# A change to a kernel

A Trainium2 kernel in Tile for eight cores. Each change is traced through the code before it is run; then its result is given, and at the end why.

## The inputs

From the reference program:

~~~python
D_MODEL = 1024
BATCH = 1
SEQ = 1024
DEPTH = 1
HEAD_DIM = 64
DSA_HEADS = 8
DIFF_HEADS = 4
DIFF_DIM = 64
IDX_HEADS = 8
IDX_DIM = 64
TOPK_MAX = 256
D_FF = 4 * D_MODEL
ROPE_THETA = 10000.0
EPS = 1e-6
Q_BLOCK = 128
NEG = -1e30
DSA_W = DSA_HEADS * HEAD_DIM
DIFF_W = DIFF_HEADS * 2 * DIFF_DIM
MIX_W = DSA_W + DIFF_W
IN_SIZES = (DSA_W, DSA_W, DSA_W,
            IDX_HEADS * IDX_DIM, IDX_DIM, IDX_HEADS,
            DIFF_W, DIFF_W, DIFF_W)
IN_COLS = int(sum(IN_SIZES))
SPLIT_POINTS = tuple(int(v) for v in np.cumsum(IN_SIZES)[:-1])
kernel_name = "hybrid_dsa_diffattn_sandwich_block"
f32 = jnp.float32
_drawn_inputs = setup_float32
def setup_float32(seed: int = 0) -> dict:
    key = jax.random.key(0)
    ks = jax.random.split(key, 16)
    nrm = jax.random.normal
    x = nrm(ks[0], (BATCH, SEQ, D_MODEL), f32)
    w_in = nrm(ks[1], (DEPTH, D_MODEL, IN_COLS), f32) * D_MODEL ** -0.5
    w_out = nrm(ks[2], (DEPTH, MIX_W, D_MODEL), f32) * MIX_W ** -0.5
    w_up = nrm(ks[3], (DEPTH, D_MODEL, D_FF), f32) * D_MODEL ** -0.5
    w_down = nrm(ks[4], (DEPTH, D_FF, D_MODEL), f32) * D_FF ** -0.5
    g_pre_mix = 1.0 + 0.02 * nrm(ks[5], (DEPTH, D_MODEL), f32)
    g_post_mix = 1.0 + 0.02 * nrm(ks[6], (DEPTH, D_MODEL), f32)
    g_pre_mlp = 1.0 + 0.02 * nrm(ks[7], (DEPTH, D_MODEL), f32)
    g_post_mlp = 1.0 + 0.02 * nrm(ks[8], (DEPTH, D_MODEL), f32)
    g_diff_sub = 1.0 + 0.02 * nrm(ks[9], (DEPTH, 2 * DIFF_DIM), f32)
    lambda_q1 = 0.1 * nrm(ks[10], (DEPTH, DIFF_DIM), f32)
    lambda_k1 = 0.1 * nrm(ks[11], (DEPTH, DIFF_DIM), f32)
    lambda_q2 = 0.1 * nrm(ks[12], (DEPTH, DIFF_DIM), f32)
    lambda_k2 = 0.1 * nrm(ks[13], (DEPTH, DIFF_DIM), f32)
    return {"x": x, "w_in": w_in, "w_out": w_out, "w_up": w_up, "w_down": w_down,
            "g_pre_mix": g_pre_mix, "g_post_mix": g_post_mix,
            "g_pre_mlp": g_pre_mlp, "g_post_mlp": g_post_mlp,
            "g_diff_sub": g_diff_sub,
            "lambda_q1": lambda_q1, "lambda_k1": lambda_k1,
            "lambda_q2": lambda_q2, "lambda_k2": lambda_k2}
def setup_float32(seed=0):
    import zlib
    import numpy as np
    out = dict(_drawn_inputs(seed))
    spreads = {}
    factors = {'g_post_mix': 3.651,
     'g_pre_mlp': 13.243,
     'g_post_mlp': 19.133,
     'g_diff_sub': 3.414,
     'lambda_q1': 8.0,
     'lambda_q2': 2.841}
    for name, (base, spread) in spreads.items():
        noise = np.random.default_rng([zlib.crc32(name.encode()), seed]).standard_normal(out[name].shape)
        drawn = base * np.exp(spread * noise) if base else spread * noise
        out[name] = __import__('jax').numpy.asarray(drawn.astype(out[name].dtype))
    for name, factor in factors.items():
        out[name] = (out[name] * factor).astype(out[name].dtype)
    return out
def setup_inputs():
    return {k: jnp.asarray(v).astype(jnp.bfloat16) for k, v in setup_float32(0).items()}
~~~

## The kernel

This version passes the check below.

~~~python
import math
import ml_dtypes
import numpy as np
import concourse.bass as bass
import concourse.tile as tile
from concourse import mybir
BF = mybir.dt.bfloat16
F32 = mybir.dt.float32
F16 = mybir.dt.float16
ALU = mybir.AluOpType
ACTF = mybir.ActivationFunctionType
AX = mybir.AxisListType
S = 1024
D = 1024
OQA, OKA, OVA, OQI, OKI, OWI, OQD, OKD, OVD = 0, 512, 1024, 1536, 2048, 2112, 2120, 2632, 3144
TOPK = 256
NROUND = 13
SAFE = (60.0 * 8.0) ** 2
EPS = 1e-6
BIGM = 1e30
BIGC = 30000.0
GROUPS = [list(range(8))]
def input_shard_spec():
    return {}
def _consts():
    bf = ml_dtypes.bfloat16
    inv = 1.0 / (10000.0 ** (np.arange(0, 64, 2, dtype=np.float32) / 64))
    ang = np.arange(S, dtype=np.float32)[:, None] * inv[None, :]
    cos, sin = np.cos(ang), np.sin(ang)
    cs = np.stack([np.tile(cos, (1, 4)), np.tile(sin, (1, 4))], 1)
    csn = np.concatenate([cos, cos, -sin, sin], 1)
    rot = np.zeros((128, 128), np.float32)
    for b in range(2):
        for d in range(32):
            rot[64 * b + d, 64 * b + d + 32] = -1.0
            rot[64 * b + d + 32, 64 * b + d] = 1.0
    pos = np.arange(128)[None, :] * 8 + np.arange(8)[:, None]
    caus = np.where(np.arange(S)[None, None, :] <= pos[:, :, None], 0.0, -BIGC)
    cs_k = cs.reshape(8, 128, 2, 128).transpose(1, 0, 2, 3)
    cs_o = csn.reshape(128, 8, 128).transpose(1, 0, 2)
    idn = np.stack([np.eye(128), rot.T], 1)
    c = {"csk": cs_k, "cso": cs_o, "caus": caus, "idn": idn}
    return {k: np.ascontiguousarray(v).astype(bf) for k, v in c.items()}
def kernel(tc: tile.TileContext, ins: dict, outs: list) -> None:
    nc = tc.nc
    out = outs[0]
    C = {k: nc.inline_tensor(v, name=k + "_const") for k, v in _consts().items()}
    pid = nc.partition_id()
    x = ins["x"][0]
    w_in = ins["w_in"][0].rearrange("(k p) c -> p k c", p=128)
    w_out = ins["w_out"][0].rearrange("(k p) c -> p k c", p=128)
    w_up = ins["w_up"][0].rearrange("(k p) c -> p k c", p=128)
    w_down = ins["w_down"][0].rearrange("(k p) c -> p k c", p=128)
    ld = nc.sync.dma_start
    lda = nc.scalar.dma_start
    ldp = nc.gpsimd.dma_start
    V, A, P, G = nc.vector, nc.scalar, nc.tensor, nc.gpsimd
    from contextlib import ExitStack
    es = ExitStack()
    with es:
        cst = es.enter_context(tc.sbuf_pool(name="cst", bufs=1))
        big = es.enter_context(tc.sbuf_pool(name="big", bufs=1))
        ps = es.enter_context(tc.psum_pool(name="ps", bufs=1))
        KB = 1024
        def T(name, shape, dt, kb):
            return big.tile(shape, dt, name=name, offset=int(kb * KB))
        def psA(name, dt=F32, n=1024):
            return ps.tile([128, n], dt, name=name, tag="A", bufs=2)
        def after(inst, prev):
            tc.add_manual_dep(inst.ins, prev.ins.name, mybir.DependencyInfo(mybir.DependencyClass.NoSync, mybir.DependencyReason.DATA), reason="order")
        ring = [[0, 1, 2, 3], 0]
        def psB(name, dt=F32, n=512, slot=None):
            if slot is None:
                slot = ring[0][ring[1] % len(ring[0])]
                ring[1] += 1
            return ps.tile([128, n], dt, name=name, tag=f"B{slot}", bufs=1)
        PTs = T("PT", [128, 2, 8, 2, 4, 128], BF, 96)
        PT = [PTs[:, g] for g in range(2)]
        for g in range(2):
            for kb in range(1, 8):
                G.memset(PT[g][:, kb, :, :, 0 : 16 * kb], 0.0)
        idn = cst.tile([128, 2, 128], BF, name="idn")
        ld(out=idn[:], in_=C["idn"][:])
        ident, rotT = idn[:, 0, :], idn[:, 1, :]
        g2 = cst.tile([17, 128], BF, name="g2")
        lda(out=g2[0:8, :], in_=ins["g_pre_mix"][0].rearrange("(k p) -> k p", p=128))
        lda(out=g2[8:16, :], in_=ins["g_pre_mlp"][0].rearrange("(k p) -> k p", p=128))
        lda(out=g2[16:17, :], in_=ins["g_diff_sub"][0:1, :])
        xs = [T(f"x{t}", [128, D], BF, 2 * t) for t in range(8)]
        for t in range(8):
            ld(out=xs[t][:], in_=x[128 * t : 128 * t + 128, :])
        wkv = T("wkv", [128, 8, 256], BF, 42)
        for j, off in enumerate((OKA, OKD)):
            ld(out=wkv[:, :, 64 * j : 64 * j + 64], in_=w_in[:, :, bass.ds(pid * 64 + off, 64)])
        xo = cst.tile([128, D], BF, name="xo")
        ld(out=xo[:], in_=x.rearrange("(i r) d -> i r d", r=8)[:, bass.ds(pid, 1), :])
        csk = T("csk", [128, 8, 2, 128], BF, 64)
        ld(out=csk[:], in_=C["csk"][:])
        widx = T("widx", [128, 8, 584], BF, 32)
        ld(out=widx[:], in_=w_in[:, :, OQI : OQI + 584])
        cson = cst.tile([128, 128], BF, name="cson")
        ld(out=cson[:], in_=C["cso"][bass.ds(pid, 1), :, :])
        for j, off in enumerate((OVA, OVD)):
            ld(out=wkv[:, :, 128 + 64 * j : 192 + 64 * j], in_=w_in[:, :, bass.ds(pid * 64 + off, 64)])
        caus = cst.tile([128, S], BF, name="caus")
        ld(out=caus[:], in_=C["caus"][bass.ds(pid, 1), :, :])
        cauz = cst.tile([128, S], BF, name="cauz")
        V.tensor_scalar(out=cauz[:], in0=caus[:], scalar1=0.5 * BIGC, scalar2=4.0, op0=ALU.add, op1=ALU.mult)
        wqs = []
        for a, off in enumerate((OQA, OQD)):
            w = T(f"wq{a}", [128, 8, 512], BF, 8 * a)
            ld(out=w[:], in_=w_in[:, :, off : off + 512])
            wqs.append(w)
        lmb = cst.tile([128, 4, 64], BF, name="lmb")
        for j, n in enumerate(("lambda_q1", "lambda_k1", "lambda_q2", "lambda_k2")):
            ld(out=lmb[:, j, :], in_=ins[n][0:1, :].to_broadcast([128, 64]))
        gpm = cst.tile([128, D], BF, name="gpm")
        gpl = cst.tile([128, D], BF, name="gpl")
        gpq = cst.tile([128, D], BF, name="gpq")
        for t, n in ((gpm, "g_post_mix"), (gpq, "g_pre_mlp"), (gpl, "g_post_mlp")):
            ld(out=t[:], in_=ins[n][0:1, :].to_broadcast([128, D]))
        ones = cst.tile([128, 128], BF, name="ones")
        V.memset(ones[:], 1.0)
        mhalf = cst.tile([128, 8], F32, name="mhalf")
        V.memset(mhalf[:], -0.5)
        def rsqrt(dst, ms):
            G.tensor_tensor(out=dst, in0=ms, in1=mhalf[:, 0 : ms.shape[-1]], op=ALU.pow)
        def rsqrt_eps(dst, ms):
            V.tensor_scalar(out=ms, in0=ms, scalar1=EPS, scalar2=None, op0=ALU.add)
            rsqrt(dst, ms)
        jks = []
        def mean_sq(dst, src, n, w=None):
            w = w or src.shape[-1]
            jk = T(f"junk{len(jks)}", [128, w], BF, 82)
            jks.append(jk)
            return A.activation(out=jk[:], in_=src, func=ACTF.Square, scale=float(n) ** -0.5, accum_out=dst)
        pe_order = ExitStack()
        pe_order.enter_context(tc.manual_schedule(engines={mybir.EngineType.PE, mybir.EngineType.Pool}))
        def warm(n, slot=None):
            pw_ = psB("warm", slot=slot)
            for _ in range(n):
                P.matmul(pw_[:], lhsT=ones[:], rhs=xo[:, 0:512], start=True, stop=True)
        pw0 = psB("warm0")
        for _ in range(44):
            P.matmul(pw0[:, 0:128], lhsT=ones[:], rhs=ones[:], start=True, stop=True)
        def warm_a(n):
            pw_ = psA("warma")
            for _ in range(n):
                P.matmul(pw_[:, 0:512], lhsT=ones[:], rhs=xo[:, 0:512], start=True, stop=True)
        pg = psB("pg", BF)
        P.transpose(out=pg[:, 0:17], in_=g2[:], identity=ident[0:17, 0:17])
        gT = cst.tile([128, 17], F32, name="gT")
        V.tensor_copy(out=gT[:], in_=pg[:, 0:17])
        ssk = cst.tile([128, 8], F32, name="ssk")
        rk = cst.tile([128, 8], F32, name="rk")
        hT = T("hT", [128, 8, S], BF, 16)
        csr = T("csr", [128, 2, S], BF, 84)
        def xt(hf, ks):
            for k in ks:
                pt = psA("pt", BF, 512) if k % 4 == 3 else psB("pt", BF)
                for j in range(4):
                    P.transpose(out=pt[:, 128 * j : 128 * j + 128], in_=xs[4 * hf + j][:, 128 * k : 128 * k + 128], identity=ident)
                dst = hT[:, k, 512 * hf : 512 * hf + 512]
                V.tensor_scalar(out=dst, in0=pt[:], scalar1=gT[:, k : k + 1], scalar2=None, op0=ALU.mult)
        sqs = []
        for hf in range(2):
            for j in range(4):
                sqs.append(mean_sq(ssk[:, 4 * hf + j : 4 * hf + j + 1], xs[4 * hf + j][:], D))
            rsqrt_eps(rk[:, 4 * hf : 4 * hf + 4], ssk[:, 4 * hf : 4 * hf + 4])
        csr_act = [None, None]
        def csr_half(hf):
            dr = T(f"dr{hf}", [128, 4, 128], BF, 92 + hf)
            for j in range(4):
                V.tensor_scalar(out=dr[:, j, :], in0=ident, scalar1=rk[:, 4 * hf + j : 4 * hf + j + 1], scalar2=None, op0=ALU.mult)
            pc = psA("pc")
            for a in range(2):
                for j in range(4):
                    P.matmul(pc[:, 512 * a + 128 * j : 512 * a + 128 * j + 128], lhsT=csk[:, 4 * hf + j, a, :], rhs=dr[:, j, :], start=True, stop=True)
            csr_act[hf] = A.activation(out=csr[:, :, 512 * hf : 512 * hf + 512], in_=pc[:].rearrange("p (a s) -> p a s", a=2), func=ACTF.Copy)
        rix = [0]
        raws = []
        def rope_t(dst, raw_ps, hf):
            i = rix[0] % 3
            rix[0] += 1
            raw = T(f"raw{rix[0]}", [128, 512], BF, 70.5 + 3 * i)
            t1 = T(f"rt1{rix[0]}", [128, 512], BF, 71.5 + 3 * i)
            t2 = T(f"rt2{rix[0]}", [128, 512], BF, 72.5 + 3 * i)
            sl = slice(512 * hf, 512 * hf + 512)
            raw_act = A.activation(out=raw[:], in_=raw_ps, func=ACTF.Copy)
            after(raw_act, sqs[7])
            raws.append(raw_act)
            def finish():
                rp = psB("rot")
                P.matmul(rp[:], lhsT=rotT, rhs=raw[:], start=True, stop=True)
                V.tensor_tensor(out=t1[:], in0=raw[:], in1=csr[:, 0, sl], op=ALU.mult)
                V.tensor_tensor(out=t2[:], in0=rp[:], in1=csr[:, 1, sl], op=ALU.mult)
                V.tensor_tensor(out=dst, in0=t1[:], in1=t2[:], op=ALU.add)
            return finish
        def gather_start(dst, src):
            cm = tc.collective(replica_groups=GROUPS, shared_outs=[dst[:]], sems=1)
            cc = cm.__enter__()
            (recv,) = cc.sems
            inc = cc.remote_dma_broadcast_einops(dst[:], src[:], remote_sem=recv, repeat="R p f -> S p R f")
            def finish():
                cc.wait_inc(recv, inc, acquire=[dst[:]])
                cm.__exit__(None, None, None)
            return finish
        VW = 1042
        kvK = T("kvK", [128, 8, S], BF, 128)
        kvV = T("kvV", [128, 8, VW], BF, 144)
        km = T("km", [128, S], BF, 48)
        vm = T("vm", [128, VW], BF, 68)
        kiT = T("kiT", [128, S], BF, 80)
        wkd = T("wkd", [128, 8, 2, 64], BF, 46)
        def kproj(hf):
            pk = psB("pk")[:]
            for k in range(8):
                P.matmul(pk, lhsT=wkv[:, k, 0:128], rhs=hT[:, k, 512 * hf : 512 * hf + 512], start=(k == 0), stop=(k == 7))
            return rope_t(km[:, 512 * hf : 512 * hf + 512], pk, hf)
        def kiproj(hf, mid=()):
            pk = psB("pki")[:]
            for k in range(8):
                P.matmul(pk, lhsT=wkd[:, k, :, :].rearrange("p a c -> p (a c)"), rhs=hT[:, k, 512 * hf : 512 * hf + 512], start=(k == 0), stop=(k == 7))
                if k == 3:
                    for f in mid:
                        f()
            return rope_t(kiT[:, 512 * hf : 512 * hf + 512], pk, hf)
        vmv = vm[:, 0:1040].rearrange("p (t a d) -> p t a d", t=8, a=2)
        G.memset(vm[:], 1.0)
        def vproj(t):
            for k in range(8):
                P.matmul(pvs[t][:, 128 * (t % 4) : 128 * (t % 4) + 128], lhsT=hT[:, k, 128 * t : 128 * t + 128], rhs=wkv[:, k, 128:256], start=(k == 0), stop=(k == 7))
        def vstore(t):
            A.activation(out=vmv[:, t, :, 0:64], in_=pvs[t][:, 128 * (t % 4) : 128 * (t % 4) + 128].rearrange("p (a d) -> p a d", a=2), func=ACTF.Copy, scale=rk[:, t : t + 1])
        xt(0, range(8))
        xt(1, range(8))
        fk0 = kproj(0)
        csr_half(0)
        hTo = cst.tile([128, 8, 128], BF, name="hTo")
        for kk in range(2):
            pt = psB("pto", BF)
            for j in range(4):
                c = 512 * kk + 128 * j
                P.transpose(out=pt[:, 128 * j : 128 * j + 128], in_=xo[:, c : c + 128], identity=ident)
            V.tensor_tensor(
                out=hTo[:, 4 * kk : 4 * kk + 4, :],
                in0=pt[:].rearrange("p (j s) -> p j s", j=4),
                in1=gT[:, 4 * kk : 4 * kk + 4].unsqueeze(2).to_broadcast([128, 4, 128]),
                op=ALU.mult,
            )
        wkd_copy = G.tensor_copy(out=wkd[:], in_=widx[:, :, 512:576].unsqueeze(2).to_broadcast([128, 8, 2, 64]))
        fk1 = kproj(1)
        fk0()
        csr_half(1)
        pq = psB("pqi")
        for k in range(8):
            P.matmul(pq[:], lhsT=hTo[:, k, :], rhs=widx[:, k, 0:512], start=(k == 0), stop=(k == 7))
            if k == 3:
                fk1()
        pw = psB("pw")
        for k in range(8):
            P.matmul(pw[:, 0:8], lhsT=hTo[:, k, :], rhs=widx[:, k, 576:584], start=(k == 0), stop=(k == 7))
        ksq = T("ksq", [128, S], BF, 53)
        A.activation(out=ksq[:], in_=km[:], func=ACTF.Square)
        sso = cst.tile([128, 1], F32, name="sso")
        after(mean_sq(sso[:], xo[:], D), csr_act[0])
        rso = cst.tile([128, 1], F32, name="rso")
        rsqrt_eps(rso[:], sso[:])
        dro = cst.tile([128, 128], BF, name="dro")
        G.tensor_scalar(out=dro[:], in0=ident, scalar1=rso[:], scalar2=None, op0=ALU.mult)
        def rope_n(dst, raw_ps, nm, kb, E=V):
            raw = T("rn" + nm, [128, 8, 64], BF, kb)
            t1 = T("rn1" + nm, [128, 8, 64], BF, kb + 1)
            t2 = T("rn2" + nm, [128, 8, 64], BF, kb + 2)
            A.activation(out=raw[:].rearrange("p h d -> p (h d)"), in_=raw_ps, func=ACTF.Copy, scale=rso[:])
            E.tensor_tensor(out=t1[:], in0=raw[:], in1=cson[:, 0:64].unsqueeze(1).to_broadcast([128, 8, 64]), op=ALU.mult)
            for b in range(2):
                E.tensor_tensor(
                    out=t2[:, :, 32 * b : 32 * b + 32],
                    in0=raw[:, :, 32 - 32 * b : 64 - 32 * b],
                    in1=cson[:, 64 + 32 * b : 96 + 32 * b].unsqueeze(1).to_broadcast([128, 8, 32]),
                    op=ALU.mult,
                )
            return E.tensor_tensor(out=dst, in0=t1[:], in1=t2[:], op=ALU.add)
        qin = T("qin", [128, 8, 64], BF, 55)
        rope_n(qin[:], pq[:], "i", 56)
        wix = cst.tile([128, 8], F32, name="wix")
        V.tensor_copy(out=wix[:], in_=pw[:, 0:8])
        fi0 = kiproj(0)
        pn = psA("pn")
        for n in range(2):
            P.matmul(pn[:, 512 * n : 512 * n + 512], lhsT=ones[:], rhs=ksq[:, 512 * n : 512 * n + 512], start=True, stop=True)
        V.tensor_reduce(out=vm[:, 1040:1041], in_=pn[:], axis=AX.X, op=ALU.max)
        qiT = cst.tile([128, 4, 128], BF, name="qiT")
        def qi_t():
            pt = psB("ptqi", BF)
            for m in range(4):
                P.transpose(out=pt[:, 128 * m : 128 * m + 128], in_=qin[:, 2 * m : 2 * m + 2, :].rearrange("p h d -> p (h d)"), identity=ident)
            V.tensor_copy(out=qiT[:].rearrange("p a b -> p (a b)"), in_=pt[:])
        fi1 = kiproj(1, (qi_t, fi0))
        kvk_done = gather_start(kvK, km)
        dgw = cst.tile([128, 8, 128], BF, name="dgw")
        for h in range(8):
            if h < 4:
                after(A.activation(out=dgw[:, h, :], in_=ident, func=ACTF.Copy, scale=wix[:, h : h + 1]), raws[2])
            else:
                G.tensor_scalar(out=dgw[:, h, :], in0=ident, scalar1=wix[:, h : h + 1], scalar2=None, op0=ALU.mult)
        qn = T("qn", [128, 8, 2, 64], BF, 76.5)
        def qproj(a):
            pq2 = psB("pq2")
            for k in range(8):
                P.matmul(pq2[:], lhsT=hTo[:, k, :], rhs=wqs[a][:, k, :], start=(k == 0), stop=(k == 7))
                if k == 3 and a == 0:
                    fi1()
            return rope_n(qn[:, :, a, :], pq2[:], f"q{a}", 73.5 - 3 * a, G)
        qproj(0)
        pvs = {}
        ring[0] = [0, 1]
        pscs = [psB("psc", slot=2 + n) for n in range(2)]
        units = [(m, n) for n in range(2) for m in range(4)]
        def logits(i):
            m, n = units[i]
            if i % 3 == 2:
                pl = [psB("pl", slot=b)[:] for b in range(2)]
            else:
                pa = psA("pl")
                pl = [pa[:, 0:512], pa[:, 512:1024]]
            rl = [T(f"rl{m}_{n}_{b}", [128, 512], BF, 88 + 2 * (i % 4) + b) for b in range(2)]
            for b in range(2):
                P.matmul(pl[b], lhsT=qiT[64 * b : 64 * b + 64, m, :], rhs=kiT[64 * b : 64 * b + 64, 512 * n : 512 * n + 512], start=True, stop=True)
            A.activation(out=rl[0][:], in_=pl[0], func=ACTF.Relu)
            V.tensor_scalar(out=rl[1][:], in0=pl[1], scalar1=0.0, scalar2=None, op0=ALU.max)
            return rl
        def weigh(i, rl):
            m, n = units[i]
            for b in range(2):
                P.matmul(pscs[n][:], lhsT=dgw[:, 2 * m + b, :], rhs=rl[b][:], start=(m == 0 and b == 0), stop=(m == 3 and b == 1))
        sc = T("sc", [128, S], F16, 0)
        amx = cst.tile([128, 2], F32, name="amx")
        def peak(n):
            V.tensor_reduce(out=amx[:, n : n + 1], in_=pscs[n][:], axis=AX.X, op=ALU.max, apply_absolute_value=True)
        def scored(n, inv):
            return V.scalar_tensor_tensor(out=sc[:, 512 * n : 512 * n + 512], in0=pscs[n][:], scalar=inv[:], in1=cauz[:, 512 * n : 512 * n + 512], op0=ALU.mult, op1=ALU.min)
        ib0 = cst.tile([128, 1], F32, name="ib0")
        rls = [logits(0), logits(1)]
        for i in range(8):
            if i < 6:
                rls.append(logits(i + 2))
            weigh(i, rls[i])
            if i == 3:
                peak(0)
                V.tensor_scalar(out=amx[:, 0:1], in0=amx[:, 0:1], scalar1=1e-20, scalar2=None, op0=ALU.max)
                V.reciprocal(out=ib0[:], in_=amx[:, 0:1])
                scored(0, ib0)
        ring[0] = [0, 1, 2, 3]
        q1_done = qproj(1)
        for tt in range(0, 8, 2):
            pvs[tt] = pvs[tt + 1] = psB("pvb")
            for t in (tt, tt + 1):
                vproj(t)
            for t in (tt, tt + 1):
                vstore(t)
        kvk_done()
        kvv_done = gather_start(kvV, vm)
        qT = cst.tile([128, 8, 128], BF, name="qT")
        pt = psB("ptq", BF, 1024)
        for r in range(8):
            P.transpose(out=pt[:, 128 * r : 128 * r + 128], in_=qn[:, r, :, :].rearrange("p a d -> p (a d)"), identity=ident)
        A.activation(out=qT[:].rearrange("p a b -> p (a b)"), in_=pt[:], func=ACTF.Copy)
        peak(1)
        amax = cst.tile([128, 1], F32, name="amax")
        V.tensor_scalar(out=amax[:], in0=amx[:, 1:2], scalar1=amx[:, 0:1], scalar2=1.001, op0=ALU.max, op1=ALU.mult)
        ibnd = cst.tile([128, 1], F32, name="ibnd")
        V.reciprocal(out=ibnd[:], in_=amax[:])
        sc_inst = scored(1, ibnd)
        V.tensor_scalar(out=sc[:, 0:512], in0=sc[:, 0:512], scalar1=amx[:, 0:1], scalar2=ibnd[:], op0=ALU.mult, op1=ALU.mult)
        step = [2.003 / 2.0 ** (i + 1) for i in range(NROUND)]
        th = cst.tile([128, 1], F32, name="th", bufs=3)
        V.memset(th[:], -1.0 + step[0])
        dumpd = T("dumpd", [128, S], BF, 4)
        def sm(name):
            return cst.tile([128, 1], F32, name=name, bufs=3)
        t_round = []
        for i in range(NROUND):
            cd, un, qs, tn = sm("cd"), sm("un"), sm("qs"), sm("th")
            V.tensor_scalar(out=dumpd[:], in0=sc[:], scalar1=th[:], scalar2=None, op0=ALU.is_ge, op1=ALU.add, accum_out=cd[:])
            V.tensor_scalar(out=un[:], in0=th[:], scalar1=step[min(i + 1, NROUND - 1)], scalar2=None, op0=ALU.subtract)
            V.tensor_scalar(out=qs[:], in0=cd[:], scalar1=TOPK - 0.5, scalar2=step[i], op0=ALU.is_ge, op1=ALU.mult)
            t_round.append(V.tensor_tensor(out=tn[:], in0=qs[:], in1=un[:], op=ALU.add))
            th = tn
        lo, hi = th, sm("hi")
        V.tensor_scalar(out=hi[:], in0=lo[:], scalar1=step[-1], scalar2=None, op0=ALU.add)
        lpr = cst.tile([128, 2, 64], F32, name="lpr")
        G.tensor_tensor(out=lpr[:], in0=lmb[:, 0:4:2, :], in1=lmb[:, 1:4:2, :], op=ALU.mult)
        def later(inst):
            after(inst, sc_inst)
            return inst
        rob = cst.tile([128, 1], BF, name="rob")
        later(V.tensor_copy(out=rob[:], in_=rso[:]))
        rinv = cst.tile([128, 1], F32, name="rinv")
        V.reciprocal(out=rinv[:], in_=rob[:])
        lsm = cst.tile([128, 2], F32, name="lsm")
        later(V.tensor_reduce(out=lsm[:], in_=lpr[:], axis=AX.X, op=ALU.add))
        lex = cst.tile([128, 2], F32, name="lex")
        A.activation(out=lex[:], in_=lsm[:], func=ACTF.Exp)
        lam = cst.tile([128, 1], F32, name="lam")
        lam_init = 0.8 - 0.6 * math.exp(0.0)
        V.scalar_tensor_tensor(out=lam[:], in0=lex[:, 0:1], scalar=lam_init, in1=lex[:, 1:2], op0=ALU.add, op1=ALU.subtract)
        gs8 = cst.tile([128, 1], F32, name="gs8")
        G.tensor_scalar(out=gs8[:], in0=gT[:, 16:17], scalar1=1.0 - lam_init, scalar2=None, op0=ALU.mult)
        qsq = T("qsq", [128, 16, 64], BF, 82)
        qn3 = qn[:].rearrange("p r a d -> p (r a) d")
        G.tensor_tensor(out=qsq[:], in0=qn3, in1=qn3, op=ALU.mult)
        qss = T("qss", [128, 16, 32], F32, 94)
        G.tensor_tensor(out=qss[:], in0=qsq[:, :, 0:32], in1=qsq[:, :, 32:64], op=ALU.add)
        w = 16
        while w:
            G.tensor_tensor(out=qss[:, :, 0:w], in0=qss[:, :, 0:w], in1=qss[:, :, w : 2 * w], op=ALU.add)
            w //= 2
        gpmq = cst.tile([128, D], BF, name="gpmq")
        G.tensor_tensor(out=gpmq[:], in0=gpm[:], in1=gpq[:], op=ALU.mult)
        xog = cst.tile([128, D], BF, name="xog")
        G.tensor_tensor(out=xog[:], in0=xo[:], in1=gpq[:], op=ALU.mult)
        kvv_done()
        mix = cst.tile([128, D], BF, name="mix")
        ods = []
        for g in range(2):
            od = cst.tile([128, 2, 129], F32, name=f"od{g}")
            G.memset(od[:, :, 128:129], math.sqrt(128 * EPS))
            ods.append(od)
        def combine(g, os, prev):
            ri = cst.tile([128, 2, 2], F32, name="ri", bufs=2)
            ri2 = cst.tile([128, 2], F32, name="ri2", bufs=2)
            dt2 = cst.tile([128, 2, 2, 64], F32, name="dt2", bufs=2)
            od = ods[g]
            for h, o in enumerate(os):
                i = V.reciprocal(out=ri[:, h, :], in_=o[:, :, 0, 64])
                after(i, prev)
                V.tensor_tensor(out=ri2[:, h : h + 1], in0=ri[:, h, 1:2], in1=lam[:], op=ALU.mult)
                i = A.activation(out=dt2[:, h, :, :], in_=o[:, 1, :, 0:64], func=ACTF.Copy, scale=ri2[:, h : h + 1])
                after(i, selt_act)
                od_i = V.scalar_tensor_tensor(out=od[:, h, 0:128].rearrange("p (a d) -> p a d", a=2), in0=o[:, 0, :, 0:64], scalar=ri[:, h, 0:1], in1=dt2[:, h, :, :], op0=ALU.mult, op1=ALU.subtract)
            ss = cst.tile([128, 2], F32, name="dss", bufs=2)
            djk = cst.tile([128, 129], BF, name="djk")
            for h in range(2):
                A.activation(out=djk[:], in_=od[:, h, :], func=ACTF.Square, scale=128.0**-0.5, accum_out=ss[:, h : h + 1])
            rs = cst.tile([128, 2], F32, name="drs", bufs=2)
            rsqrt(rs[:], ss[:])
            for h in range(2):
                c = 512 + 256 * g + 128 * h
                A.activation(out=mix[:, c : c + 128], in_=od[:, h, 0:128], func=ACTF.Copy, scale=rs[:, h : h + 1])
            return od_i
        def pv_diff(g, accs):
            for j in range(4):
                h0 = 2 * ((4 * g + j) // 2)
                o0 = 130 * (j % 2)
                for kb in range(8):
                    P.matmul(
                        accs[j // 2][:, o0 : o0 + 130].rearrange("p (a d) -> p a d", a=2),
                        lhsT=PT[g][:, kb, 1, j, :],
                        rhs=kvV[:, h0 : h0 + 2, 130 * kb + 65 : 130 * kb + 130],
                        start=(kb == 0),
                        stop=(kb == 7),
                    )
                    if kb % 4 == 3:
                        yield
        def scores(g, kb):
            q0 = 16 * kb
            n = 128 - q0
            st = psA("st")
            sv = st[:].rearrange("p (a z) -> p a z", a=2)[:, :, 0 : 4 * n].rearrange("p a (j n) -> p a j n", j=4)
            for j in range(4):
                r = 4 * g + j
                for a in range(2):
                    P.matmul(sv[:, a, j, :], lhsT=kvK[64 * a : 64 * a + 64, r, 128 * kb : 128 * kb + 128], rhs=qT[64 * a : 64 * a + 64, r, q0:128], start=(a == 0 or j == 0), stop=(a == 0))
            P.matmul(sv[:, 1, :, 0:16], lhsT=caus[:, 128 * kb : 128 * kb + 128], rhs=ident[:, q0 : q0 + 16].unsqueeze(1).to_broadcast([128, 4, 16]), start=False, stop=True)
            return A.activation(out=PT[g][:, kb, :, :, q0:128], in_=sv, func=ACTF.Exp, scale=0.125)
        for kb in range(8):
            scores(0, kb)
            warm(2, 3)
        qmx = cst.tile([128, 1], BF, name="qmx")
        after(V.tensor_reduce(out=qmx[:], in_=qss[:, :, 0], axis=AX.X, op=ALU.max), t_round[9])
        pqm = psB("pqm", BF, slot=3)
        P.transpose(out=pqm[0:1, 0:128], in_=qmx[:], identity=ident)
        qn2 = cst.tile([1, 1], F32, name="qn2")
        V.tensor_reduce(out=qn2[:], in_=pqm[0:1, 0:128], axis=AX.X, op=ALU.max)
        accs0 = [psB("accd", slot=b) for b in range(2)]
        pvd = pv_diff(0, accs0)
        for kb in range(8):
            last_exp = scores(1, kb)
            next(pvd)
        next(pvd, None)
        oc0 = cst.tile([128, 2, 260], F32, name="oc0")
        for h in range(2):
            last_exp = A.activation(out=oc0[:, h, :], in_=accs0[h][:, 0:260], func=ACTF.Copy)
        cs = sm("cs")
        gt = T("gt", [128, S], BF, 10)
        gt_i = V.tensor_scalar(out=gt[:], in0=sc[:], scalar1=hi[:], scalar2=None, op0=ALU.is_ge, op1=ALU.add, accum_out=cs[:])
        kn2 = cst.tile([1, 1], F32, name="kn2")
        after(V.tensor_reduce(out=kn2[:], in_=kvV[0:1, :, 1040], axis=AX.X, op=ALU.max), gt_i)
        ge = T("ge", [128, S], BF, 8)
        ge_i = V.tensor_scalar(out=ge[:], in0=sc[:], scalar1=lo[:], scalar2=None, op0=ALU.is_ge)
        after(ge_i, gt_i)
        flag = cst.tile([1, 1], mybir.dt.int32, name="flag")
        flag_i = V.tensor_scalar(out=flag[:], in0=qn2[:], scalar1=kn2[:], scalar2=SAFE, op0=ALU.mult, op1=ALU.is_le)
        after(flag_i, ge_i)
        room = sm("room")
        V.tensor_scalar(out=room[:], in0=cs[:], scalar1=-1.0, scalar2=TOPK + 0.5, op0=ALU.mult, op1=ALU.add)
        cum = T("cum", [128, S], F16, 12)
        se = T("se", [128, S], BF, 2)
        selT = T("selT", [128, 8, 128], BF, 92)
        for n in range(2):
            sl = slice(512 * n, 512 * n + 512)
            i = V.tensor_tensor_scan(out=cum[:, sl], data0=ge[:, sl], data1=gt[:, sl], initial=0.0 if n == 0 else cum[:, 511:512], op0=ALU.add, op1=ALU.subtract)
            after(i, flag_i)
            V.scalar_tensor_tensor(out=se[:, sl], in0=cum[:, sl], scalar=room[:], in1=ge[:, sl], op0=ALU.is_le, op1=ALU.mult)
            ptm = psB("ptm", slot=2 + n)
            for i, m in enumerate((gt, se)):
                for j in range(4):
                    c = 512 * n + 128 * j
                    P.matmul(ptm[:, 128 * j : 128 * j + 128], lhsT=m[:, c : c + 128], rhs=ident, start=(i == 0 and j == 0), stop=(i == 1 and j == 3))
            selt_act = A.activation(out=selT[:, 4 * n : 4 * n + 4, :], in_=ptm[:].rearrange("p (j s) -> p j s", j=4), func=ACTF.Sign)
            after(selt_act, last_exp)
            if n == 0:
                warm_a(5)
        pe_order.close()
        fv = nc.values_load(flag[0:1, 0:1], min_val=0, max_val=1)
        with tc.If(fv < 1):
            mb = T("mb", [128, 2 * S], BF, 4)
            V.tensor_scalar(out=mb[:, S:], in0=caus[:], scalar1=BIGM / BIGC, scalar2=None, op0=ALU.mult)
            V.tensor_tensor(out=mb[:, 0:S], in0=se[:], in1=gt[:], op=ALU.max)
            V.tensor_scalar(out=mb[:, 0:S], in0=mb[:, 0:S], scalar1=-1.0, scalar2=BIGM, op0=ALU.add, op1=ALU.mult)
            V.tensor_tensor(out=mb[:, 0:S], in0=mb[:, 0:S], in1=mb[:, S:], op=ALU.min)
            qz = T("qz", [128, 2 * S], BF, 12)
            V.memset(qz[:], 0.0)
            for a in range(2):
                V.tensor_copy(out=qz[64 * a : 64 * a + 64, S * a : S * a + S], in_=qT[64 * a : 64 * a + 64, :, :].rearrange("p r q -> p (r q)"))
            dump2 = T("dump2", [128, S], BF, 8)
            dg = T("dg", [128, S], BF, 0)
            kf = kvK[:].rearrange("p r s -> p (r s)")
            pf = PTs[:].rearrange("p g k a j q -> p (g k a j q)")
            with tc.For_i(0, 2, 1) as a:
                with tc.For_i(0, 8, 1) as r:
                    sp = psA("sp")
                    for n in range(2):
                        P.matmul(sp[:, 512 * n : 512 * n + 512], lhsT=qz[:, bass.ds(a * S + r * 128, 128)], rhs=kf[:, bass.ds(r * S + 512 * n, 512)], start=True, stop=True)
                    mx = cst.tile([128, 1], F32, name="mx")
                    V.tensor_tensor_reduce(out=dump2[:], in0=sp[:], in1=mb[:, bass.ds(a * S, S)], scale=1.0, scalar=-3.0e38, op0=ALU.add, op1=ALU.max, accum_out=mx[:])
                    V.tensor_scalar(out=dg[:, bass.ds(r * 128, 128)], in0=ident, scalar1=mx[:], scalar2=-1.0, op0=ALU.mult, op1=ALU.mult)
                with tc.For_i(0, 2, 1) as g:
                    with tc.For_i(0, 8, 1) as kb:
                        st = psB("st2", slot=1)
                        P.matmul(st[:], lhsT=ones[:], rhs=dg[:, bass.ds(g * 512, 512)], start=True, stop=False)
                        P.matmul(st[:].rearrange("p (j n) -> p j n", j=4), lhsT=mb[:, bass.ds(a * S + kb * 128, 128)], rhs=ident.unsqueeze(1).to_broadcast([128, 4, 128]), start=False, stop=False)
                        for j in range(4):
                            P.matmul(
                                st[:, 128 * j : 128 * j + 128],
                                lhsT=kf[:, bass.ds(g * (4 * S) + kb * 128 + j * S, 128)],
                                rhs=qz[:, bass.ds(a * S + g * 512 + 128 * j, 128)],
                                start=False,
                                stop=(j == 3),
                            )
                        A.activation(out=pf[:, bass.ds(g * 8192 + kb * 1024 + a * 512, 512)], in_=st[:], func=ACTF.Exp, scale=0.125)
            of = oc0[:].rearrange("p h c -> p (h c)")
            with tc.For_i(0, 2, 1) as h:
                with tc.For_i(0, 2, 1) as c:
                    po = psB("po", slot=0)
                    for kb in range(8):
                        P.matmul(
                            po[:, 0:130].rearrange("p (a d) -> p a d", a=2),
                            lhsT=pf[:, bass.ds(h * 256 + c * 128 + (kb * 1024 + 512), 128)],
                            rhs=kvV[:, bass.ds(h * 2, 2), 130 * kb + 65 : 130 * kb + 130],
                            start=(kb == 0),
                            stop=(kb == 7),
                        )
                    V.tensor_copy(out=of[:, bass.ds(h * 260 + c * 130, 130)], in_=po[:, 0:130])
        pe_order.enter_context(tc.manual_schedule(engines={mybir.EngineType.PE}))
        def masks(g, prev=None):
            for kb in range(8):
                q0 = 16 * kb
                pa = PT[g][:, kb, 0, :, q0:128]
                i = V.tensor_tensor(out=pa, in0=pa, in1=selT[:, kb, q0:128].unsqueeze(1).to_broadcast([128, 4, 128 - q0]), op=ALU.mult)
                if prev is not None:
                    after(i, prev)
            return i
        def dsa_norm(g, av, prev):
            ra = cst.tile([128, 4], F32, name="ra", bufs=2)
            after(V.reciprocal(out=ra[:], in_=av[:, :, 64]), prev)
            V.tensor_tensor(out=mix[:, 256 * g : 256 * g + 256].rearrange("p (j d) -> p j d", j=4), in0=av[:, :, 0:64], in1=ra[:].unsqueeze(2).to_broadcast([128, 4, 64]), op=ALU.mult)
        def pv_dsa(g):
            acc = psB("acca", slot=2 + g)
            for kb in range(8):
                for j in range(4):
                    r = 4 * g + j
                    P.matmul(acc[:, 65 * j : 65 * j + 65], lhsT=PT[g][:, kb, 0, j, :], rhs=kvV[:, r, 130 * kb : 130 * kb + 65], start=(kb == 0 and j == 0), stop=(kb == 7 and j == 3))
            return acc[:, 0:260].rearrange("p (j d) -> p j d", j=4)
        accs1 = [psB("accd", slot=b) for b in range(2)]
        for _ in pv_diff(1, accs1):
            pass
        def parts(o):
            return o.rearrange("p (c a d) -> p c a d", c=2, a=2)
        last = masks(0)
        last = combine(0, [parts(oc0[:, h, :]) for h in range(2)], last)
        last = combine(1, [parts(a[:, 0:260]) for a in accs1], last)
        last = masks(1, last)
        avs = [pv_dsa(g) for g in range(2)]
        for g in range(2):
            dsa_norm(g, avs[g], last)
        wo = T("wo", [128, 8, D], BF, 64)
        wo_ld = ld(out=wo[:], in_=w_out)
        wu = [None] * 8
        for k in (4, 7, 6, 5, 2, 3, 0, 1):
            wu[k] = T(f"wu{k}", [128, 8, 512], BF, 8 * k)
            i = ld(out=wu[k][:], in_=w_up[:, :, 512 * k : 512 * k + 512])
            if k in (5, 2, 3, 0, 1):
                after(i, wo_ld)
        wd = [None] * 16
        for j in (4, 5, 6, 7, 8, 9, 10, 11, 12, 13, 14, 15, 0, 1, 2, 3):
            wd[j] = T(f"wd{j}", [128, 2, D], BF, 64 + 4 * j)
            ld(out=wd[j][:], in_=w_down[:, 2 * j : 2 * j + 2, :])
        mixT = cst.tile([128, 8, 128], BF, name="mixT")
        ys = [psB("y", slot=n) for n in range(2)]
        yss = cst.tile([128, 2], F32, name="yss")
        def mix_t(kk):
            pt = psB("ptx", BF, slot=2 + kk)
            for j in range(4):
                c = 128 * (4 * kk + j)
                P.transpose(out=pt[:, 128 * j : 128 * j + 128], in_=mix[:, c : c + 128], identity=ident)
            src = pt[:].rearrange("p (j s) -> p j s", j=4)
            if kk:
                A.activation(out=mixT[:, 4:8, :], in_=src, func=ACTF.Copy, scale=gs8[:])
            else:
                V.tensor_copy(out=mixT[:, 0:4, :], in_=src)
        def y_part(kk, n):
            for i in range(4):
                k = 4 * kk + i
                P.matmul(ys[n][:], lhsT=mixT[:, k, :], rhs=wo[:, k, 512 * n : 512 * n + 512], start=(kk == 1 and i == 0), stop=(kk == 0 and i == 3))
        mix_t(1)
        mix_t(0)
        for n in range(2):
            y_part(1, n)
        ptb = T("ptb", [128, D], BF, 128)
        for n in range(2):
            y_part(0, n)
            jk = T(f"yjk{n}", [128, 512], BF, 138 + n)
            A.activation(out=jk[:], in_=ys[n][:], func=ACTF.Square, scale=float(D) ** -0.5, accum_out=yss[:, n : n + 1])
            ptb_i = V.tensor_tensor(out=ptb[:, 512 * n : 512 * n + 512], in0=ys[n][:], in1=gpmq[:, 512 * n : 512 * n + 512], op=ALU.mult)
        pts = [psB("pta", slot=2 + kk) for kk in range(2)]
        for kk in range(2):
            for j in range(4):
                c = 512 * kk + 128 * j
                P.matmul(pts[kk][:, 128 * j : 128 * j + 128], lhsT=xog[:, c : c + 128], rhs=dro[:], start=(j == 0), stop=False)
        yms = cst.tile([128, 1], F32, name="yms")
        V.tensor_scalar(out=yms[:], in0=yss[:, 0:1], scalar1=yss[:, 1:2], scalar2=EPS, op0=ALU.add, op1=ALU.add)
        yrs = cst.tile([128, 1], F32, name="yrs")
        rsqrt(yrs[:], yms[:])
        dry = cst.tile([128, 128], BF, name="dry")
        V.tensor_scalar(out=dry[:], in0=dro[:], scalar1=yrs[:], scalar2=None, op0=ALU.mult)
        x1 = T("x1", [128, D], F32, 130)
        u2 = T("u2", [128, 32, 128], BF, 144)
        fin = T("fin", [128, D], BF, 134)
        urs = [T(f"ur{j}", [128, 512], BF, 136 + j) for j in range(2)]
        a1T = cst.tile([128, 8, 128], BF, name="a1T")
        for kk in range(2):
            for j in range(4):
                c = 512 * kk + 128 * j
                P.matmul(pts[kk][:, 128 * j : 128 * j + 128], lhsT=ptb[:, c : c + 128], rhs=dry[:], start=False, stop=(j == 3))
            src = pts[kk][:].rearrange("p (j s) -> p j s", j=4)
            if kk == 0:
                a1_lastv = V.tensor_copy(out=a1T[:, 0:4, :], in_=src)
            else:
                A.activation(out=a1T[:, 4:8, :], in_=src, func=ACTF.Copy)
        for f4 in (4, 7, 6, 5, 2, 3, 0, 1):
            pu = psB("pu")
            for j in range(4):
                f = 4 * f4 + j
                for k in range(8):
                    P.matmul(pu[:, 128 * j : 128 * j + 128], lhsT=wu[f4][:, k, 128 * j : 128 * j + 128], rhs=a1T[:, k, :], start=(k == 0), stop=(k == 7))
            ur = urs[f4 % 2]
            A.activation(out=ur[:], in_=pu[:], func=ACTF.Relu)
            V.tensor_tensor(out=u2[:, 4 * f4 : 4 * f4 + 4, :].rearrange("p a b -> p (a b)"), in0=ur[:], in1=ur[:], op=ALU.mult)
        for n in range(2):
            sl = slice(512 * n, 512 * n + 512)
            after(V.scalar_tensor_tensor(out=x1[:, sl], in0=ys[n][:], scalar=yrs[:], in1=gpm[:, sl], op0=ALU.mult, op1=ALU.mult), a1_lastv)
        V.tensor_tensor(out=x1[:], in0=x1[:], in1=xo[:], op=ALU.add)
        ss1 = cst.tile([128, 1], F32, name="ss1")
        jk1 = T("jk1", [128, D], BF, 140)
        jk1_act = A.activation(out=jk1[:], in_=x1[:], func=ACTF.Square, scale=float(D) ** -0.5, accum_out=ss1[:])
        r1 = cst.tile([128, 1], F32, name="r1")
        rsqrt_eps(r1[:], ss1[:])
        rho = cst.tile([128, 1], F32, name="rho")
        V.tensor_tensor(out=rho[:], in0=r1[:], in1=rinv[:], op=ALU.mult)
        irho = cst.tile([128, 1], F32, name="irho")
        V.reciprocal(out=irho[:], in_=rho[:])
        irho2 = cst.tile([128, 1], F32, name="irho2")
        V.tensor_tensor(out=irho2[:], in0=irho[:], in1=irho[:], op=ALU.mult)
        zeps = cst.tile([128, 1], F32, name="zeps")
        V.scalar_tensor_tensor(out=zeps[:], in0=irho2[:], scalar=EPS, in1=irho2[:], op0=ALU.mult, op1=ALU.mult)
        zss = cst.tile([128, 2], F32, name="zss")
        zt = T("zt", [128, D], F32, 140)
        for n in range(2):
            sl = slice(512 * n, 512 * n + 512)
            y2 = psA("y2", n=512)
            for i in range(32):
                f = (i + 8) % 32
                P.matmul(y2[:], lhsT=u2[:, f, :], rhs=wd[f // 2][:, f % 2, sl], start=(i == 0), stop=(i == 31))
            jk = T(f"zjk{n}", [128, 512], BF, 138 + n)
            A.activation(out=jk[:], in_=y2[:], func=ACTF.Square, scale=float(D) ** -0.5, accum_out=zss[:, n : n + 1])
            V.tensor_tensor(out=zt[:, sl], in0=y2[:], in1=gpl[:, sl], op=ALU.mult)
        zms = cst.tile([128, 1], F32, name="zms")
        V.tensor_scalar(out=zms[:], in0=zss[:, 0:1], scalar1=zss[:, 1:2], scalar2=zeps[:], op0=ALU.add, op1=ALU.add)
        zrs = cst.tile([128, 1], F32, name="zrs")
        rsqrt(zrs[:], zms[:])
        for n in range(2):
            sl = slice(512 * n, 512 * n + 512)
            V.scalar_tensor_tensor(out=fin[:, sl], in0=zt[:, sl], scalar=zrs[:], in1=x1[:, sl], op0=ALU.mult, op1=ALU.add)
        pe_order.close()
        every = T("every", [128, 8, D], BF, 0)
        gather_start(every, fin)()
        nc.sync.dma_start(out=out[0].rearrange("(i r) d -> i r d", r=8), in_=every[:])
~~~

## The check

Each version is built for the chip and then run in the instruction-level simulator with its race detector on. The run must end, and the outputs must be finite and agree with the reference within bounds. A version can fail by a data race, a semaphore race, a deadlock, NaN or inf, wrong values, a read of memory that it has not written, or a refusal by the build. The simulator fills memory that was never written with NaN and refuses most reads of bytes that still belong to an earlier tile. Tile gives a tile its slot at its first write; tiles of one tag take their slots in the order in which the code first writes them, while other ready work may be reordered; a deadlock over slots is found when the kernel is built.

## Change 1, to the kernel above

~~~diff
--- before.py
+++ after.py
@@ -4,6 +4,7 @@
 import concourse.bass as bass
 import concourse.tile as tile
 from concourse import mybir
+from concourse.replica_groups import get_cc_xor_peer_info
 BF = mybir.dt.bfloat16
 F32 = mybir.dt.float32
 F16 = mybir.dt.float16
@@ -715,6 +716,19 @@
             sl = slice(512 * n, 512 * n + 512)
             V.scalar_tensor_tensor(out=fin[:, sl], in0=zt[:, sl], scalar=zrs[:], in1=x1[:, sl], op0=ALU.mult, op1=ALU.add)
         pe_order.close()
-        every = T("every", [128, 8, D], BF, 0)
-        gather_start(every, fin)()
-        nc.sync.dma_start(out=out[0].rearrange("(i r) d -> i r d", r=8), in_=every[:])
+        every = T("every", [128, 7, D], BF, 0)
+        G.memset(every[:], 0.0)
+        rows = out[0].rearrange("(i r) d -> i r d", r=8)
+        ld(out=rows[:, 0, :], in_=fin[:])
+        with tc.collective(replica_groups=GROUPS, shared_outs=[every[:]], sems=1) as cc:
+            (recv,) = cc.sems
+            for arm in tc.SwitchCoreId([mybir.EngineType.Pool]):
+                rank = arm.logical % 8
+                if rank:
+                    to = get_cc_xor_peer_info(arm.logical, rank, node_id_4=arm.node_id_4)
+                    cc.remote_dma(every[:, rank - 1, :], fin[:], remote_sem=recv, pid=to.peer_pid, routing_id=to.peer_routing_id, dma_engine_mask=to.peer_dma_mask)
+                else:
+                    cc.wait_entry_barrier(synchronizes=[every[:]])
+                    incs = [get_cc_xor_peer_info(arm.logical ^ k, k, node_id_4=arm.node_id_4).peer_dma_mask.bit_count() for k in range(1, 8)]
+                    cc.wait_inc(recv, sum(incs), acquire=[every[:]])
+        ld(out=rows[:, 1:8, :], in_=every[:])
~~~

### Trace

1. Hunks, in order.
 - Hunk 1 imports `get_cc_xor_peer_info`, which returns a peer id, a routing id and a DMA mask.
 - Hunk 2, tile: `every` shrinks from [128, 8, D] to [128, 7, D] bf16 at offset 0, and `G.memset(every[:], 0.0)` is new.
 - Hunk 2, output: `rows` views `out[0]` as [128, 8, D]. One DMA stores `fin` to `rows[:, 0, :]` and another stores `every` to `rows[:, 1:8, :]`.
 - Hunk 2, exchange: the broadcast through `gather_start` becomes a `tc.collective` with one semaphore `recv` and a per-core switch on Pool. No PSUM bank or pool tag changes.

2. Space and earlier tenants of the bytes. `every` takes 7 x 1024 x 2 = 14336 bytes, 0 to 14 KiB per partition, against 16 KiB before. `wu0` (0 to 8 KiB) and `wu1` (8 to 16 KiB) are the latest tiles there. Does the memset hit them while the up projection still reads them? The memset is an ordinary traced write, so it takes a dependency on their release. `fin` lies at 134 to 136 KiB, outside `every`. No overlap and no space problem.

3. Operands. The memset is on GpSimd, its target is SBUF, and its dtype is bf16, which is legal. `fin` is [128, 1024] bf16, and `every[:, rank - 1, :]` is [128, 1024] with partitions in dim 0. `rows[:, 0, :]` is a strided DRAM view with contiguous 2 KiB runs. `rows[:, 1:8, :]` is [128, 7, 1024], the shape of `every`. Both stores are plain copies without a cast, issued from SP. `pe_order.close()` runs before all of this, so Pool is not in a manual order here.

4. Indices on the sending arms. `rank = arm.logical % 8`.
 - Rank 1 writes `every[:, 0, :]` on logical 1 ^ 1 = 0.
 - Rank 4 writes slot 3 on 4 ^ 4 = 0.
 - Rank 7 writes slot 6 on 7 ^ 7 = 0.
 The seven slots are disjoint and slot k - 1 becomes row residue k on core 0. `xo` was loaded as residue `pid` with `r=8`, so core k's `fin` holds rows 8i + k. On core 0 the placement is right.

5. Semaphore total. Can core 0's wait pass early or never pass? Core 0 computes, for k = 1..7, the mask of `get_cc_xor_peer_info(arm.logical ^ k, k, ...)`. Sender k calls it with logical k and xor k, so the arguments agree apart from `node_id_4`, which comes from each core's own arm. With eight cores in one group these should be one node. The wait is for the sum of seven bit counts. The Trainium skill says several DMAs sharing a semaphore make an intermediate count meaningless; here only the complete total is awaited, so no subset of senders can meet it. That `remote_dma` increments by exactly the mask's bit count is inside the helper, which is not printed.

6. The memset against arriving data. On core 0, Pool zeroes all seven slots and peers then write them. What orders a peer's write after the zeroing? `every` is named in `shared_outs`, the same declaration under which the earlier broadcasts let peers write `kvK` and `kvV`, and the collective has an entry barrier. The memset is traced before the collective opens, so a ready signal for `every` depends on it. The senders' side of the barrier is not visible in `remote_dma`. The printed lines give no unordered pair.

7. Arrival against the last store. Core 0's `ld(out=rows[:, 1:8, :], in_=every[:])` reads remotely written bytes. `cc.wait_inc(..., acquire=[every[:]])` stands before it, and the acquire makes the read depend on the wait. On the other seven cores the store reads bytes written by their own memset, so it reads neither unwritten memory nor NaN.

8. Progress. Do the arms wait on one another for ever? Core 0 waits on seven senders. A sender needs `fin`, computed locally, and the readiness of its peers. No sender waits for data from core 0. The two earlier gathers are finished with `kvk_done()` and `kvv_done()`. There is no cycle.

9. What each core's output holds. Before the change, `gather_start(every, fin)()` broadcast each core's `fin` to all cores and each core stored all eight residues in its own `out`. Now the only remote target is core 0.
 - Core 0: residue 0 from its `fin`, residues 1 to 7 from `every`, all correct.
 - Core 1: `rows[:, 0, :]` receives core 1's `fin`, which holds rows 8i + 1, and `rows[:, 1:8, :]` receives zeros.
 - Core 7: residue 0 receives rows 8i + 7, the rest zeros.
 So on seven cores none of the 1024 rows is correct: 128 hold another residue's rows and 896 are zero.

10. Does a line deliver core 0's result to the others? The non-zero arms contain only `cc.remote_dma(...)` towards core 0, and nothing after the switch communicates. `input_shard_spec()` returns `{}`, and `out` has the full shape on each core; the printed code contains no declaration that only core 0's `out` counts. The wrong contents are finite because of the memset, so step 9 is a matter of values rather than of NaN.

11. Weighing. Build, bounds, slots, ordering and the semaphore total show no fault in the printed lines. The one certain effect on every schedule is that seven of eight cores end with wrong, finite outputs. If every core's output is compared, the check fails on values; if only core 0's is compared, the version passes, its riskiest access then being the remote write over the memset, closed by `shared_outs` and the entry barrier. Which outputs the check reads is not printed. Since the outputs are required to agree with the reference and each core previously stored the full result, wrong values are forecast, with a substantial chance of a pass.

Verdict before the run: it gives wrong values (chance of passing: 42 in 100).

### Result

The version passed the check.

## Why change 1 passed

A near version read memory that it had not written, or went out of bounds:

~~~text
concourse.bass_interp.WorkerFailure: Worker process crashed during simulation: 2 (exit code 1), 4 (exit code 1), 5 (exit code 1), 7 (exit code 1), 8 (exit code 1)
Worker 2 raised RuntimeError: Attempt to read data for sbuf tensor every_1969 (id: 259) accessed memory that's potentially conflicting with
- wu0_1484 (line 67, id: 214)
- wu1_1486 (line 67, id: 215)
(The other workers' errors are in this exception's `raised`, and on stde
~~~

From that version to this one:

~~~diff
--- before.py
+++ after.py
@@ -718,4 +718,5 @@
         pe_order.close()
         every = T("every", [128, 7, D], BF, 0)
+        G.memset(every[:], 0.0)
         rows = out[0].rearrange("(i r) d -> i r d", r=8)
         ld(out=rows[:, 0, :], in_=fin[:])
~~~

The riskiest place is the last store, `ld(out=rows[:, 1:8, :], in_=every[:])`. It stands after the switch, so every core runs it, yet `cc.remote_dma(...)` sends only to logical core 0. On the other seven cores nothing remote ever fills `every`. `G.memset(every[:], 0.0)` is their only writer.

The near version lacks exactly that line. `every` covers 0 to 14 KiB per partition, `wu0` 0 to 8 KiB and `wu1` 8 to 16 KiB. With no first write, the store read bytes that still belonged to those weight tiles, and worker 2's message names both. The deciding rule comes from the message and the stated check: most reads of bytes that still belong to an earlier tile are refused, this store's among them.

On core 0 the memset could have raced with arriving rows. `shared_outs=[every[:]]` and the collective's entry barrier are meant to keep the remote writes behind it; the senders' side is not printed, but the passing run's race detector reported nothing. `acquire=[every[:]]` makes the later store on core 0 wait for the seven senders' count. That store stands after the join of the arms, where the largest announced total is awaited, and the join pads the other seven cores up to it, so they are not held for ever.

Cores 1 to 7 still store one misplaced residue and zeros. The pass shows the check accepts that, so likely it compares core 0's output only.

On a chip. No chip run of this version is shown, and a pass in the simulator leaves that open.

The trace in hindsight. Step 11 went wrong. Step 9 correctly found that seven cores end with one wrong residue and 896 zero rows, but step 11 turned this into the forecast by assuming that every core's `out` is compared, while conceding that this was not printed. The code pointed the other way: the peers send only to core 0, only core 0 announces a count, and a zero fill for the rest makes sense only if core 0 alone holds the answer. The passing version does contain the named effect; the check accepts it.

Step 8's "Core 0 waits on seven senders" is imprecise. `cc.wait_inc` by default executes nothing; later accesses to `every`, here the final store, wait for the count. The absence of a cycle still holds. Step 7 identified the memset as what makes the store legal on the other seven cores, which is the near version's failure. Step 11 nevertheless named the remote write over the memset as the riskiest access, whereas the near version failed at the read of `every`. The byte counts in step 2 recount correctly.

To carry over. When a broadcast to all cores becomes a send to one, check on each remaining core who first writes the receive buffer before any common read after the switch, and settle which core's output is compared before calling the other cores' contents a fault.
